# A change to a kernel

A Trainium2 kernel in raw Bass. Each change is traced through the code before it is run; then its result is given, and at the end why.

## The inputs

From the reference program:

~~~python
D_MODEL = 1024
BATCH = 1
SEQ = 1024
DEPTH = 1
RET_HEADS = 4
RET_DK = 128
RET_DV = 256
RET_CHUNK = 128
RET_QK = RET_HEADS * RET_DK
RET_V = RET_HEADS * RET_DV
ROPE_BASE = 10000.0
CONV_WIDTH = 1024
CONV_K = 3
IN_SPLITS = (RET_QK, RET_QK, RET_V, RET_V, CONV_WIDTH, CONV_WIDTH, CONV_WIDTH, D_MODEL, D_MODEL)
IN_WIDTH = 2 * RET_QK + 2 * RET_V + 3 * CONV_WIDTH + 2 * D_MODEL
PEER_HEADS = 8
PEER_NKEYS = 128
PEER_NEXPERTS = PEER_NKEYS * PEER_NKEYS
PEER_QDIM = 256
PEER_HALF = PEER_QDIM // 2
PEER_TOPK = 16
PEER_TOK_BLOCK = 128
PLE_DIM = 256
EPS = 1e-6
kernel_name = "hybrid_retention_shortconv_peer_block"
_drawn_inputs = setup_inputs
def setup_inputs(seed: int = 0) -> dict:
    key = jax.random.key(seed)
    ks = jax.random.split(key, 24)
    f32 = jnp.float32
    nrm = lambda k, shape, scale: jax.random.normal(k, shape, f32) * scale
    return {
        "x": nrm(ks[0], (BATCH, SEQ, D_MODEL), 1.0),
        "p": nrm(ks[1], (DEPTH, BATCH, SEQ, PLE_DIM), 1.0),
        "g_mix": 1.0 + nrm(ks[2], (DEPTH, D_MODEL), 0.01),
        "w_in": nrm(ks[3], (DEPTH, D_MODEL, IN_WIDTH), D_MODEL ** -0.5),
        "conv_w": nrm(ks[4], (DEPTH, CONV_K, CONV_WIDTH), CONV_K ** -0.5),
        "conv_b": nrm(ks[5], (DEPTH, CONV_WIDTH), 0.01),
        "w_ret_up": nrm(ks[6], (DEPTH, RET_V, D_MODEL), RET_V ** -0.5),
        "w_conv_up": nrm(ks[7], (DEPTH, CONV_WIDTH, D_MODEL), CONV_WIDTH ** -0.5),
        "w_out": nrm(ks[8], (DEPTH, D_MODEL, D_MODEL), D_MODEL ** -0.5),
        "g_ffn": 1.0 + nrm(ks[9], (DEPTH, D_MODEL), 0.01),
        "w_peer_q": nrm(ks[10], (DEPTH, D_MODEL, PEER_HEADS * PEER_QDIM), D_MODEL ** -0.5),
        "peer_k1": nrm(ks[11], (DEPTH, PEER_HEADS, PEER_NKEYS, PEER_HALF), PEER_HALF ** -0.5),
        "peer_k2": nrm(ks[12], (DEPTH, PEER_HEADS, PEER_NKEYS, PEER_HALF), PEER_HALF ** -0.5),
        "peer_u": nrm(ks[13], (DEPTH, PEER_NEXPERTS, D_MODEL), D_MODEL ** -0.5),
        "peer_v": nrm(ks[14], (DEPTH, PEER_NEXPERTS, D_MODEL), 0.5),
        "g_ple": 1.0 + nrm(ks[15], (DEPTH, D_MODEL), 0.01),
        "w_ple_proj": nrm(ks[16], (DEPTH, PLE_DIM, D_MODEL), PLE_DIM ** -0.5),
        "w_ple_gate": nrm(ks[17], (DEPTH, D_MODEL, D_MODEL), D_MODEL ** -0.5),
        "g_final": 1.0 + nrm(ks[18], (D_MODEL,), 0.01),
    }
def setup_inputs(seed=0):
    import zlib
    import numpy as np
    out = dict(_drawn_inputs(seed))
    spreads = {}
    factors = {'conv_b': 3.753, 'g_ffn': 2.716, 'g_ple': 8.0, 'g_final': 5.812}
    for name, (base, spread) in spreads.items():
        noise = np.random.default_rng([zlib.crc32(name.encode()), seed]).standard_normal(out[name].shape)
        drawn = base * np.exp(spread * noise) if base else spread * noise
        out[name] = __import__('jax').numpy.asarray(drawn.astype(out[name].dtype))
    for name, factor in factors.items():
        out[name] = (out[name] * factor).astype(out[name].dtype)
    return out
~~~

## The kernel

This version passes the check below. Parts that the changes do not touch are left out, as marked.

~~~python
import collections
from contextlib import ExitStack
import numpy as np
import concourse.bass as bass
from concourse import mybir
F32 = mybir.dt.float32
F32R = mybir.dt.float32r
BF16 = mybir.dt.bfloat16
U32 = mybir.dt.uint32
ALU = mybir.AluOpType
ACT = mybir.ActivationFunctionType
AX_X = mybir.AxisListType.X
P = 128
D = 1024
T = 1024
DC = D // P
HALF = 512
HEADS, DK, DV = 4, 128, 256
CHUNK = 128
NCH = T // CHUNK
PH, NKEYS, TOPK = 8, 128, 16
# ... lines 22 to 42 left out
NS = 3
TS = NS * P
TDN = T - TS
ND = TT - NS
HD = TDN // 2
# ... lines 48 to 57 left out
WIDTH = (TS, TDN)
START = (0, TS)
CHUNKS = (TS // CHUNK, TDN // CHUNK)
FULL = ((0, 0, HALF), (HALF, HALF, HALF))
PARTS = (((0, 0, TS),), ((0, 0, HD), (HALF, HD, HD)))
# ... lines 63 to 93 left out
def row_homes():
    homes, before, turn, last, used = [], [], [], {}, collections.Counter()
    for k in range(DOTS):
        ring = RING if k < due(SHIFT_ROWS) else RING_END if k < A_DOTS else RING_B
        home = min(ring, key=lambda r: last.get(r, -1))
# ... lines 99 to 102 left out
        last[home] = k
# ... lines 104 to 111 left out
        self.uses, self.filled0, self.before = uses, filled, before
# ... lines 113 to 136 left out
class Steps:
    def __init__(self, eng, sem):
        self.eng, self.sem, self.n, self.k = eng, sem, 0, 0
    def mark(self, ins):
        ins.then_inc(self.sem, 1)
        self.n, self.k = self.n + 1, self.k + 1
    def then(self, ins):
        self.mark(ins)
        self.eng.wait_ge(self.sem, self.n)
# ... lines 146 to 153 left out
def build(nc, x_t, p_t, stream, u_rows, v_rows, key_t, gains, conv_c, rope, head_c, shape_c, out_t,
          score_d, act_d, gate_d, res_d):
    with ExitStack() as ctx:
        def sem(name):
            return ctx.enter_context(nc.semaphore(name))
        def psum(name):
            return ctx.enter_context(nc.psum_tensor(name, [P, 2 * HALF], F32))
        base = (nc.sbuf_base + 31) // 32 * 32
        def region(start):
            at = [start]
            def lay(name, shape, dt):
                t = nc.alloc_sbuf_tensor_at(name, shape, dt, offset=at[0])
                size = int(np.prod(shape[1:])) * (2 if dt == BF16 else 4)
                at[0] += (size + 31) // 32 * 32
                return t
# ... lines 169 to 171 left out
        set2 = set1 + 16 * K4
        res0 = set2 + 16 * K4
        ring0 = res0 + 8 * K4
        tmp0 = ring0 + 6 * K4
        const0 = tmp0 + 5 * K4
        lay = region(const0)
        ident = lay("ident", [P, P], F32)
        iota = lay("iota", [P, P], F32)
# ... lines 180 to 186 left out
        lay = region(ring0)
# ... lines 188 to 190 left out
        lay = region(set1)
        a_hi, a_lo = [None] * 2, [None] * 2
        mix_hi, mix_lo = [None] * 2, [None] * 2
        for ps in range(2):
            lay = region(set1)
            a_hi[ps] = lay(f"a_hi{ps}", [P, DC, WIDTH[ps]], F32R)
            a_lo[ps] = lay(f"a_lo{ps}", [P, DC, WIDTH[ps]], F32R)
            lay = region(set2)
            mix_hi[ps] = lay(f"mix_hi{ps}", [P, DC, WIDTH[ps]], F32R)
            mix_lo[ps] = lay(f"mix_lo{ps}", [P, DC, WIDTH[ps]], F32R)
        lay = region(res0)
        res = lay("res", [P, DC, T], F32)
        hot = nc.alloc_sbuf_tensor_at("hot", [P, DC, T], F32, offset=res0)
        nt0, rowb, sg, pbuf, z = [], [], [], [], []
        for k, w in enumerate((TS, TDN, T)):
            lay = region(tmp0)
            nt0.append(lay(f"nt0_{k}", [P, w], F32))
            rowb.append(lay(f"rowb{k}", [P, 4, w], F32))
            if k < 2:
                lay = region(tmp0)
# ... lines 211 to 216 left out
        rows = [nc.alloc_sbuf_tensor_at(f"rows{i}", [P, D], F32, offset=at) for i, at in enumerate(
            [set1 + 40 * 1024 + i * K4 for i in range(6)] + [set2 + 48 * 1024, set2 + 52 * 1024, set2 + 56 * 1024]
            + [tmp0 + i * K4 for i in range(5)])]
        out0 = nc.alloc_sbuf_tensor_at("out0", [P, D], F32, offset=ring0 + 5 * K4)
        kT, qT, swapped, vrow, ktok, vtok, sdec, state, y, g, cos, sin = [], [], [], [], [], [], [], [], [], [], [], []
        for ps in range(2):
            w, n = WIDTH[ps], CHUNKS[ps]
            lay = region(set2)
# ... lines 225 to 234 left out
            lay = region(set2 + 12 * w * 4)
            y.append(lay(f"y{ps}", [P, 2, w], F32))
            g.append(lay(f"g{ps}", [P, 2, w], F32))
        lay = region(set2 + 40 * 1024)
# ... lines 239 to 243 left out
        lay = region(set2 + 48 * 1024)
        atok = [lay(f"atok{t}", [P, D], F32) for t in range(2)]
        s_ix = lay("s_ix", [P, NS, PH, 3 * TOPK], U32)
        lay = region(set2 + 61 * 1024)
        s_gate = lay("s_gate", [P, NS, P], F32)
        s_dot = lay("s_dot", [P, NS, P], F32)
        lay = region(set2 + 30 * 1024)
        keys0 = lay("keys0", [P, 2 * PH, NKEYS], F32)
        lay = region(tmp0 + 12800)
        s_left = lay("s_left", [P, 2, NKEYS], F32)
# ... lines 254 to 256 left out
        atok.append(nc.alloc_sbuf_tensor_at("atok2", [P, D], F32, offset=tmp0 + 4 * K4))
        lay = region(set1 + 40 * 1024)
        sc = lay("sc", [P, NS, 2 * PH, NKEYS], F32)
        lay = region(set1 + 40 * 1024)
# ... lines 261 to 264 left out
        lay = region(set1)
        scores = lay("scores", [P, PH * 2, NKEYS], F32)
        gbuf = [lay(f"gbuf{i}", [P, NKEYS, TB], F32) for i in range(2)]
        lay = region(set1 + 2 * K4)
        qrow1 = lay("qrow1", [P, 2, TDN], F32)
        stage = lay("stage", [P, 2, TDN], F32)
        keys1 = lay("keys1", [P, 2 * PH, NKEYS], F32)
        qrow, keys = [hot[:, 0:2, 0:TS], qrow1], [keys0, keys1]
        lay = region(tmp0)
        eq = lay("eq", [P, PH * TOPK, TOPK], BF16)
        left = lay("left", [P, 2, NKEYS], F32)
        cand = lay("cand", [P, CANDS], F32)
        candl = lay("candl", [P, CANDS], F32)
        v16 = lay("v16", [P, 2, TOPK], F32)
        sel_ix = lay("sel_ix", [P, PH, 3 * TOPK], U32)
        sel_v = lay("sel_v", [P, PH, TOPK], F32)
        pos = [lay(f"pos{i}", [P, PH, TOPK], U32) for i in range(2)]
        picked = lay("picked", [P, 3, P], F32)
        gsum = lay("gsum", [P, PH], F32)
        packed = [lay(f"packed{i}", [P, 3, P], F32) for i in range(2)]
        oh = nc.alloc_sbuf_tensor_at("oh", [P, DC, P], F32, offset=set2 + 40 * 1024)
        actb = nc.alloc_sbuf_tensor_at("actb", [P, 2, TDN], F32, offset=set2 + 56 * 1024)
        v_hi, v_lo, h_hi, h_lo, h32 = [], [], [], [], []
        for u in range(2):
            lay = region(set1 if u == 0 else set2)
            v_hi.append(lay(f"v_hi{u}", [P, EG, D], F32R))
            v_lo.append(lay(f"v_lo{u}", [P, EG, D], F32R))
            h_hi.append(lay(f"h_hi{u}", [P, EG, TDN], F32R))
            h_lo.append(lay(f"h_lo{u}", [P, EG, TDN], F32R))
            h32.append(nc.alloc_sbuf_tensor_at(f"h32_{u}", [P, EG, TDN], F32,
                                               offset=(set1 if u == 0 else set2) + 42 * 1024))
        gate_first = nc.alloc_sbuf_tensor_at("gate_first", [P, NBLK, EG, TB], F32, offset=tmp0)
        v_raw = nc.alloc_sbuf_tensor_at("v_raw", [P, EG, D], F32, offset=set1 + 4 * K4)
        gate_in = nc.alloc_sbuf_tensor_at("gate_in", [P, NBLK, EG, TB], F32, offset=ring0 + 2 * K4)
        lay = region(set2 + 14 * K4)
        p_raw = lay("p_raw", [P, 2, T], F32)
        lay = region(set1)
        ple = lay("ple", [P, DC, T], F32)
        p_hi = lay("p_hi", [P, 2, T], F32R)
        p_lo = lay("p_lo", [P, 2, T], F32R)
        fg = lay("fg", [P, 2, T], F32)
        lay = region(set1 + 12 * K4)
        p_whi = lay("p_whi", [P, 2, D], F32R)
        p_wlo = lay("p_wlo", [P, 2, D], F32R)
        lay = region(set2)
        b_hi = lay("b_hi", [P, DC, T], F32R)
        b_lo = lay("b_lo", [P, DC, T], F32R)
        main = [psum("main0"), psum("main1")]
        scr = [psum("scr0"), psum("scr1")]
        def cols(t, ps):
            return t[:, 0:TS] if ps == 0 else t[:, :].rearrange("p (a n) -> p a n", a=2)[:, :, 0:HD]
        def alike(ap, ps):
            return ap if ps == 0 else ap.rearrange("p (a n) -> p a n", a=2)
        def res_row(c, ps):
            if ps == 2:
                return res[:, c, :]
            at = slice(START[ps], START[ps] + WIDTH[ps])
            return res[:, c, at] if isinstance(c, int) else res[:, bass.ds(c, 1), at].rearrange("p a t -> p (a t)")
        def hot_half(i):
            at = i % 4
            if at < 2:
                return hot[:, 4 * at:4 * at + 4, 0:2 * P].rearrange("p t (a n) -> p a t n", a=2)
            home = hot[:, :, 2 * P:3 * P] if at == 2 else oh[:, :, :]
            return home.rearrange("p (a t) n -> p a t n", a=2)
        def hot_key(i, which, t):
            return hot_half(i)[:, which:which + 1, t:t + 1, :].rearrange("p a t n -> p (a t n)")
# ... lines 331 to 375 left out
        atok_in = sem("atok_in")
        tops_ready = sem("tops_ready")
        exp_done = sem("exp_done")
        picked_ready = sem("picked_ready")
        idx_ready = sem("idx_ready")
        sel_filled = sem("sel_filled")
        sel_drained = sem("sel_drained")
        hot_made = sem("hot_made")
        oh_act = sem("oh_act")
        gates_filled = sem("gates_filled")
        gates_drained = sem("gates_drained")
        rows_in = [sem(f"rows_in{b}") for b in range(len(rows))]
# ... lines 388 to 416 left out
        def _(sp):
# ... lines 418 to 424 left out
            def load_rope(ps):
                for dst, row in ((cos, 0), (sin, 1)):
                    sp.dma_start(dst[ps][:, :], rope[row, :, START[ps]:START[ps] + WIDTH[ps]]).then_inc(rope_in[ps], 16)
# ... lines 428 to 432 left out
            sp.dma_start(iota[:, :], shape_c[1]).then_inc(consts_in, 16)
# ... lines 434 to 459 left out
            for half in range(2):
                at = slice(half * HALF, (half + 1) * HALF)
# ... lines 462 to 466 left out
        def _(pool):
            def split(pair, s, tile, peeled, past_v=False):
# ... lines 469 to 474 left out
                pool.tensor_tensor(w_lo[:, s, :], raw[:, s, :], w_hi[:, s, :].bitcast(F32), ALU.subtract) \
                    .then_inc(tile_split, 1)
            def low_half(s, tile):
                pool.wait_ge(hi_made, tile + 1)
                pool.tensor_tensor(w_lo[:, s, :], raw[:, s, :], w_hi[:, s, :].bitcast(F32), ALU.subtract) \
                    .then_inc(tile_split, 1)
            def out_odd(half, c):
                at = slice(half * HALF, (half + 1) * HALF)
                pool.wait_ge(row_hi, 8 * DC + 2 + DC * half + c + 1)
                pool.tensor_tensor(b_lo[:, c, at], rowb[2][:, c % 4, at], b_hi[:, c, at].bitcast(F32),
                                   ALU.subtract).then_inc(norm_lo[1], 1)
            def odd_rows(norm, first, dst_lo, dst_hi, src, cs=range(1, DC, 2)):
                for c in cs:
                    pool.wait_ge(row_hi, first + c + 1)
                    pool.tensor_tensor(dst_lo[:, c, :], src[:, c % 4, :], dst_hi[:, c, :].bitcast(F32),
                                       ALU.subtract).then_inc(norm_lo[1], 1)
# ... lines 491 to 524 left out
            for tile in range(2 * S1, 2 * B_PAIR):
# ... lines 526 to 534 left out
                if 0 <= first < EG:
                    pool.wait_ge(v_hi_made, first + 1)
                    pool.tensor_tensor(v_lo[0][:, first, :], v_raw[:, first, :], v_hi[0][:, first, :].bitcast(F32),
                                       ALU.subtract).then_inc(v_split, 1)
# ... lines 539 to 548 left out
            for n in range(NE):
                if n >= EG:
                    pool.wait_ge(v_hi_made, n + 1)
                    pool.tensor_tensor(v_lo[n // EG % 2][:, n % EG, :], raw[:, n % 2, :],
                                       v_hi[n // EG % 2][:, n % EG, :].bitcast(F32), ALU.subtract).then_inc(v_split, 1)
# ... lines 554 to 580 left out
        def _(pe):
            def tile_mm(tile, use, s, rhs_hi, rhs_lo, ready=None, norm=None, amid=None, parts=FULL):
                pe.wait_ge(tile_split, tile + 1)
                pe.wait_ge(main_drained[s], use + 1)
                for c in range(DC):
# ... lines 586 to 591 left out
                    for wt, rows in ((w_hi, rhs_hi), (w_hi, rhs_lo), (w_lo, rhs_hi)):
                        for dst, src, n in parts:
                            last = pe.matmul(main[s][:, dst:dst + n],
# ... lines 595 to 599 left out
            def fill(m, name):
                pe.wait_ge(scr_drained[m.slot(name)], m.free(name))
                return scr[m.slot(name)]
            def mean_into(slot, ones, src, w):
                for at in range(0, w, HALF):
                    n = min(HALF, w - at)
# ... lines 606 to 609 left out
            def norm_mean(norm, ps, slot):
                pe.wait_ge(sq_added, DC * (norm + 1))
                mean_into(scr[slot], ones_d, nt2[ps], (TS, TDN, T)[ps]).then_inc(stat_filled, 1)
# ... lines 613 to 618 left out
            def out_part(m, h, ps, e):
                slot = fill(m, f"o{e}")
                for n in range(CHUNKS[ps]):
                    dst = slot[:, n * CHUNK:(n + 1) * CHUNK]
                    crossed = n > 0 or ps == 1
                    last = pe.matmul(dst, vtok[ps][:, n, e * P:(e + 1) * P], sdec[ps][:, n, :],
                                     start=True, stop=not crossed)
                    if crossed:
                        before = state[ps][:, n - 1, e * P:(e + 1) * P] if n else carry[:, h - 1, e * P:(e + 1) * P]
                        last = pe.matmul(dst, before, qT[ps][:, n * CHUNK:(n + 1) * CHUNK], start=False, stop=True)
# ... lines 629 to 674 left out
            def key_scores(h, s, ps):
# ... lines 676 to 678 left out
                for t in range(CHUNKS[ps]):
                    last = pe.matmul(slot[:, t * P:(t + 1) * P], qrow[ps][:, s, t * P:(t + 1) * P],
                                     row_of(keys[ps], 2 * h + s), start=True, stop=True)
# ... lines 682 to 737 left out
            for c in range(DC):
                pe.wait_ge(row_made, DC + c + 1)
                for t, slot in enumerate((scr[0], scr[1], main[0])):
# ... lines 741 to 761 left out
            def quarter(m, half, first=None):
                for w in range(2):
                    pe.wait_ge(oh_act, 2 * m + w + 1)
                    pe.wait_ge(gates_drained, 2 * m + w + 1)
                    if w == 0 and first is not None:
                        pe.wait_ge(sel_drained, first + 1)
                    for k in range(4):
                        last = pe.matmul(scr[1][:, w * HALF + k * P:w * HALF + (k + 1) * P],
                                         hot_key(half + w, 1, k), hot_key(half + w, 0, k), start=True, stop=True)
                    last.then_inc(gates_filled, 1)
            def select(j):
                pe.wait_ge(picked_ready, j + 1)
                pe.wait_ge(gates_drained, 32 * j + 2)
                for k in range(3):
                    last = pe.transpose(scr[1][:, k * P:(k + 1) * P], picked[:, k, :], ident[:, :])
                last.then_inc(sel_filled, 1)
# ... lines 778 to 796 left out
            def group(b, u, ahead_of=lambda dt: None):
                for dt in range(DC):
                    ahead_of(dt)
                    slot = main[dt % 2]
                    pe.wait_ge(b_drained, DC * b + dt + 1)
                    for k in range(EG):
# ... lines 803 to 805 left out
                        for vt, ht in ((v_hi, h_hi), (v_hi, h_lo), (v_lo, h_hi)):
                            for half in range(2):
                                last = pe.matmul(slot[:, half * HALF:half * HALF + HD],
                                                 vt[u][:, k, dt * P:(dt + 1) * P],
                                                 ht[u][:, k, half * HD:(half + 1) * HD],
# ... lines 811 to 818 left out
            def turn_back(t, slot, src):
# ... lines 820 to 822 left out
                for c in range(DC):
                    last = pe.transpose(scr[slot][:, c * P:(c + 1) * P], src[:, c * P:(c + 1) * P], ident[:, :])
# ... lines 825 to 837 left out
            def ple_part(n):
# ... lines 839 to 843 left out
                for c in range(2):
                    col = (n % 4 * 2 + c) * P
                    for wt, pt in ((p_whi, p_hi), (p_whi, p_lo), (p_wlo, p_hi)):
                        for half in range(2):
                            last = pe.matmul(main[s][:, half * HALF:(half + 1) * HALF],
                                             wt[:, n // 4, col:col + P], pt[:, c, half * HALF:(half + 1) * HALF],
# ... lines 850 to 852 left out
            def out_mean(half):
                pe.wait_ge(sq_added, DC * (6 + half))
                at = half * HALF
                pe.matmul(scr[half][:, 0:HALF], ones_d[:, :], nt2[2][:, at:at + HALF], start=True, stop=True) \
# ... lines 857 to 862 left out
            for t in range(2 * DC):
                half, n = divmod(t, DC)
                tile_mm(F_TILE + t, F_MAIN + t // 2, t % 2, b_hi, b_lo, norm=4 + half if n == 0 else None,
                        parts=((0, half * HALF, HALF),))
# ... lines 867 to 870 left out
        def _(act):
# ... lines 872 to 876 left out
            def rough_rstd(ps, slot, done, count):
                act.activation(nt0[ps][:, :], slot[:, 0:(TS, TDN, T)[ps]], ACT.Ln, bias=eps_t[:, 0:1]).then_inc(done, 1)
                act.wait_ge(done, count + 1)
                act.activation(nt0[ps][:, :], nt0[ps][:, :], ACT.Exp, scale=-0.5).then_inc(done, 1)
            def norm_std(norm, ps, slot):
                act.wait_ge(stat_filled, norm + 1)
                rough_rstd(ps, scr[slot], std_done, 2 * norm)
            def hi_rows(dst, norm, ps):
                for c in range(DC):
                    act.wait_ge(row_made, norm * DC + c + 1)
                    act.copy(dst[:, c, :], rowb[ps][:, c % 4, :]).then_inc(row_hi, 1)
            def high_half(tile, pair, s):
                act.wait_ge(raw_in[s], 16 * pair + 16)
                act.wait_ge(tile_done, tile - 1)
                act.copy(w_hi[:, s, :], raw[:, s, :]).then_inc(hi_made, 1)
# ... lines 892 to 909 left out
            def ret_hi(cs, ps):
                for c in cs:
                    act.wait_ge(ret_ready, 8 * ps + 2 * (c // 2) + 3)
                    act.copy(mix_hi[ps][:, c, :], res_row(c, ps)).then_inc(row_hi, 1)
            def head(h, ps, first=False, last=False):
                m = retention_scratch(h, ps)
                tile, heads, w = 2 * S1 * ps + 6 * h, HEADS * ps + h, WIDTH[ps]
                if not first:
                    for e in range(2):
                        act.wait_ge(scr_filled, m.filled(f"o{e}"))
                        act.wait_ge(ret_ready, 2 * heads - 1)
                        act.copy(y[ps][:, e, :], scr[e][:, 0:w]).then_inc(scr_drained[e], 1)
                if last:
                    ret_hi(range(0, 3), ps)
                if not last:
# ... lines 925 to 928 left out
                    act.copy(alike(vrow[ps][:, :], ps), cols(main[0], ps)).then_inc(main_drained[0], 1)
# ... lines 930 to 935 left out
                if not last:
                    act.wait_ge(scr_filled, m.filled("kT"))
                    act.wait_ge(headc_in, 32 * heads + 32)
                    act.activation(ktok[ps][:, :, :].rearrange("p n k -> p (n k)"), scr[1][:, 0:w], ACT.Copy,
                                   scale=headz[:, 0:1]).then_inc(scr_drained[1], 1)
                if not first:
                    act.wait_ge(scr_filled, m.filled("var"))
                    rough_rstd(ps, scr[1], gstd_done, 2 * (heads - 1))
                if not last:
                    act.wait_ge(scr_filled, m.filled("v0"))
                    act.copy(vtok[ps][:, :, 0:P], scr[0][:, 0:w].rearrange("p (n k) -> p n k", n=CHUNKS[ps])) \
                        .then_inc(scr_drained[0], 1)
                    act.wait_ge(tile_done, tile + 4)
                    act.copy(alike(vrow[ps][:, :], ps), cols(main[1], ps)).then_inc(main_drained[1], 1)
                    act.wait_ge(scr_filled, m.filled("v1"))
                    act.copy(vtok[ps][:, :, P:DV], scr[1][:, 0:w].rearrange("p (n k) -> p n k", n=CHUNKS[ps])) \
# ... lines 952 to 955 left out
                    act.activation(alike(g[ps][:, 0, :], ps), cols(main[0], ps), ACT.Sigmoid).then_inc(sig_ready, 1)
                    act.wait_ge(tile_done, tile + 6)
                    act.activation(alike(g[ps][:, 1, :], ps), cols(main[1], ps), ACT.Sigmoid).then_inc(sig_ready, 1)
            def mixers(ps, after_heads):
# ... lines 960 to 970 left out
                def gate(tile, merged):
                    act.wait_ge(tile_done, tile + 1)
                    act.wait_ge(merged_done, merged)
                    act.activation(alike(sg[ps][:, :], ps), cols(main[0], ps), ACT.Sigmoid) \
                        .then_inc(main_drained[0], 1)
                done = 3 * DC * ps
                if ps == 0:
                    with act.Fori(0, DC) as n:
                        gate(2 * (base + M1_PAIR + n), done + n + 1)
                else:
                    for n in range(DC):
                        gate(2 * (base + M1_PAIR + n), done + n + 1)
# ... lines 983 to 990 left out
                with act.Fori(0, DC // 2) as i:
                    for k in range(2):
# ... lines 993 to 995 left out
                        act.copy(alike(sg[ps][:, :], ps), cols(main[k], ps)).then_inc(main_drained[k], 1)
# ... lines 997 to 1000 left out
                        act.copy(row_of(mix_hi[ps], 2 * i + k), z[ps][:, :]).then_inc(z_hi, 1)
                with act.Fori(0, DC) as n:
                    gate(2 * (base + M2_PAIR + n), done + 2 * DC + n + 1)
# ... lines 1004 to 1006 left out
                for c in range(DC):
                    act.wait_ge(merged_done, done + 2 * DC + c + 2)
                    act.copy(a_hi[ps][:, c, :], res_row(c, ps)).then_inc(row_hi, 1)
# ... lines 1010 to 1022 left out
                act.dma_start(keys[ps][:, :, :], key_t).then_inc(keys_in, 16)
                hi_rows(mix_hi[ps], norm, ps)
            def query(h, s, ps):
                act.wait_ge(tile_done, 2 * (S1 * ps + Q_PAIR + h) + s + 1)
                act.copy(alike(qrow[ps][:, s, :], ps), cols(main[s], ps)).then_inc(main_drained[s], 1)
# ... lines 1028 to 1031 left out
            for cs in (slice(0, 2), slice(2, DC)):
                act.dma_start(kept[:, cs, :], res[:, cs, 0:TS]).then_inc(res_st[cs.start // 2], 16)
            act.wait_ge(row_turned, DC)
            for t, slot in ((2, main[0]), (0, scr[0]), (1, scr[1])):
                act.copy(atok[t][:, :], slot[:, :]).then_inc(atok_saved, 1)
            act.wait_ge(res_st[0], 16)
            def scores_in(h, s):
                m = query_scratch(h, 0)
                act.wait_ge(scr_filled, m.filled(f"s{s}"))
                act.copy(sc[:, :, 2 * h + s, :], scr[1][:, 0:TS].rearrange("p (t n) -> p t n", t=NS)) \
# ... lines 1042 to 1044 left out
            def norm_hi(c):
                if 0 <= c < DC:
                    act.wait_ge(row_made, 2 * DC + c + 1)
                    act.copy(a_hi[1][:, c, :], rowb[1][:, c % 4, :]).then_inc(row_hi, 1)
# ... lines 1049 to 1073 left out
            def tokens_up():
# ... lines 1075 to 1077 left out
                act.copy(scr[1][:, :], atok[0][:, :]).then_inc(atok_in, 1)
                act.copy(scr[0][:, :], atok[1][:, :]).then_inc(atok_in, 1)
            mixers(1, tokens_up)
            def scores_out(h, s):
# ... lines 1082 to 1086 left out
                act.copy(stage[:, s, :], scr[1][:, 0:TDN]).then_inc(scr_drained[1], 1)
# ... lines 1088 to 1098 left out
            scores_out(PH - 1, 1)
            def softmax(n, values):
                act.wait_ge(tops_ready, n + 1)
                act.activation(values[:, :, :], values[:, :, :], ACT.Exp).then_inc(exp_done, 1)
            def load_scores(j):
                act.dma_start(scores[:, :, :], score_d[j].rearrange("p h n -> p h n")).then_inc(score_in, 16)
            for s in range(2):
                act.wait_ge(score_st[s], 16 * PH + 16)
            load_scores(1)
            def gelu(e):
                s = e % 2
                act.wait_ge(tile_done, 2 * A_PAIR + e + 1)
                act.wait_ge(act_st[s], 16 * (e // 2) + 16)
                act.activation(actb[:, s, :].rearrange("p (a t) -> p a t", a=2),
                               main[s][:, :].rearrange("p (a t) -> p a t", a=2)[:, :, 0:HD], ACT.Gelu) \
# ... lines 1114 to 1116 left out
            def weigh_hots(m):
                j, q = divmod(m, 16)
                for w in range(2):
                    act.wait_ge(hot_made, 2 * m + w + 1)
                    for k in range(4):
                        col = 8 * q + 4 * w + k
                        key = hot_key(2 * m + w, 0, k)
                        ins = act.activation(key, key, ACT.Copy, scale=packed[j % 2][:, 2, col:col + 1])
                    ins.then_inc(oh_act, 1)
            def gates_out(m):
                block = m // 4
                buf = gbuf[block % 2]
                if m % 4 == 0:
                    act.wait_ge(gate_st[block % 2], 16 * (block // 2) + 16)
                for w in range(2):
                    at = 8 * (m % 4) + 4 * w
                    act.wait_ge(gates_filled, 2 * m + w + 3)
                    act.copy(buf[:, :, at:at + 4].rearrange("p e t -> p t e"),
                             scr[1][:, w * HALF:(w + 1) * HALF].rearrange("p (t e) -> p t e", t=4)) \
# ... lines 1136 to 1146 left out
            def load_gates(b, dst):
                act.dma_start(dst[:, :, :, :].rearrange("p b e t -> p b (e t)"),
                              gate_d[:, :, EG * b:EG * (b + 1), :].rearrange("b p e t -> p b (e t)")) \
                    .then_inc(gate_ins, 16)
            def v_cast(n):
                b, k = divmod(n, EG)
                act.wait_ge(raw_in[n % 2], 16 * (B_PAIR + (n - EG) // 2) + 16)
                act.copy(v_hi[b % 2][:, k, :], raw[:, n % 2, :]).then_inc(v_hi_made, 1)
            def h_cast(b, k):
                act.wait_ge(h32_ready, EG * b + k + 1)
                act.copy(h_hi[b % 2][:, k, :], h32[b % 2][:, k, :]).then_inc(hhi_ready, 1)
            swap_at = min(m for m in range(16 * ND) if due(2 * S1 + tile_of(m) - 1) > 2 * P)
            for e in range(NE):
# ... lines 1160 to 1167 left out
                if 0 <= j < ND:
                    if k in QUARTERS:
                        gates_out(16 * j + QUARTERS.index(k))
                    if k + 1 in QUARTERS:
                        q = QUARTERS.index(k + 1)
                        weigh_hots(16 * j + q)
                        if 16 * j + q == swap_at:
                            act.wait_ge(dot_done, 2 * P)
                            act.copy(scr[0][:, :], atok[2][:, :]).then_inc(atok_in, 1)
# ... lines 1177 to 1198 left out
                if NE - EG - 3 <= e < NE - 3:
                    k = e - (NE - EG - 3)
                    act.wait_ge(v_raw_in, 16 * EG)
                    act.copy(v_hi[0][:, k, :], v_raw[:, k, :]).then_inc(v_hi_made, 1)
# ... lines 1203 to 1211 left out
            act.dma_start(res[:, :, 0:TS], kept).then_inc(res_in, 16)
            for b in range(NGRP - 1):
                act.wait_ge(b_filled, DC * b + 8)
                if b == 5:
                    act.wait_ge(dot_done, UDOTS + P)
                    act.copy(out0[:, :], scr[0][:, :]).then_inc(s_out, 1)
                if b == TURN_AT - 1:
                    act.wait_ge(dot_done, UDOTS + 2 * P)
                    act.copy(rows[13][:, :], scr[1][:, :]).then_inc(s_out, 1)
# ... lines 1221 to 1230 left out
            act.copy(rows[9][:, :], scr[0][:, :]).then_inc(s_out, 1)
# ... lines 1232 to 1234 left out
            for c in range(2):
                act.wait_ge(p_in[c], 16)
                act.copy(p_hi[:, c, :], p_raw[:, c, :]).then_inc(row_hi, 1)
            def ple_out(n):
# ... lines 1239 to 1243 left out
                act.copy(ple[:, n, :], main[s][:, :]).then_inc(main_drained[s], 1)
# ... lines 1245 to 1248 left out
            def row_std(half):
                n0 = nt0[2][:, half * HALF:(half + 1) * HALF]
                act.activation(n0, scr[0][:, half * HALF:(half + 1) * HALF], ACT.Ln, bias=eps_t[:, 0:1]) \
                    .then_inc(std_done, 1)
                act.wait_ge(std_done, 2 * (4 + half) + 1)
                act.activation(n0, n0, ACT.Exp, scale=-0.5).then_inc(std_done, 1)
            def row_of_b(k):
                half, c = divmod(k, DC)
                at = slice(half * HALF, (half + 1) * HALF)
                act.wait_ge(row_made, 4 * DC + k + 1)
                act.copy(b_hi[:, c, at], rowb[2][:, c % 4, at]).then_inc(row_hi, 1)
# ... lines 1260 to 1269 left out
            def out_std(half):
                at = slice(half * HALF, (half + 1) * HALF)
                n0 = nt0[2][:, at]
                act.wait_ge(stat_filled, 6 + half)
                act.activation(n0, scr[half][:, 0:HALF], ACT.Ln, bias=eps_t[:, 0:1]).then_inc(std_done, 1)
                act.wait_ge(std_done, 2 * (6 + half) + 1)
                act.activation(n0, n0, ACT.Exp, scale=-0.5).then_inc(std_done, 1)
            for t in range(2 * DC):
                half, n = divmod(t, DC)
                at, s = slice(half * HALF, (half + 1) * HALF), t % 2
                act.wait_ge(tile_done, F_TILE + t + 1)
                act.wait_ge(f_added, t + 1)
                act.activation(fg[:, s, 0:HALF], main[s][:, 0:HALF], ACT.Sigmoid).then_inc(main_drained[s], 1)
                act.wait_ge(f_added, t + 3)
                act.wait_ge(sq_added, 5 * DC + t - 1)
                act.activation(sqb[2][:, s, 0:HALF], res[:, n, at], ACT.Square).then_inc(sq_done, 1)
# ... lines 1286 to 1292 left out
        def _(dve):
# ... lines 1294 to 1312 left out
            def norm_rstd(norm, ps, slot):
                newton(ps, scr[slot], std_done, 2 * norm + 2, stat_drained, norm + 1)
            def norm_rows(norm, ps, first, which, dst_lo, dst_hi, spare=lambda: None):
# ... lines 1316 to 1324 left out
                for c in range(0, DC, 2):
# ... lines 1326 to 1328 left out
                    dve.tensor_tensor(dst_lo[:, c, :], rowb[ps][:, c % 4, :], dst_hi[:, c, :].bitcast(F32),
                                      ALU.subtract).then_inc(norm_lo[0], 1)
# ... lines 1331 to 1405 left out
            def pick_places(ix, at):
                settled()
                places = ix[:, :, 2 * TOPK:3 * TOPK]
                row, col = at[0][:, :, :], at[1][:, :, :]
# ... lines 1410 to 1490 left out
            def rotary(ps, dst, s):
# ... lines 1492 to 1494 left out
                dve.tensor_copy(w[64:128], cols(main[s], ps)[0:64]).then_inc(main_drained[s], 1)
            def rotary_end(ps, dst):
                steps.then(dve.tensor_tensor(swapped[ps][:, :], swapped[ps][:, :], sin[ps][:, :], ALU.mult))
                dve.tensor_tensor(dst[:, :], dst[:, :], swapped[ps][:, :], ALU.add).then_inc(kq_ready, 1)
# ... lines 1499 to 1503 left out
            def head(h, ps, first=False, last=False):
# ... lines 1505 to 1544 left out
                if not first:
# ... lines 1546 to 1550 left out
                    newton(ps, scr[1], gstd_done, 2 * heads, scr_drained[1], m.drained("var"))
# ... lines 1552 to 1557 left out
                if not last:
# ... lines 1559 to 1565 left out
                    for n in range(3 + ps):
                        kv = scr[0][:, n * DV:(n + 1) * DV]
                        held = row_of(carry, h)
                        dst = held if ps == 0 and n == 2 else state[ps][:, n, :]
                        if n == 0 and ps == 0:
                            ins = dve.tensor_copy(dst, kv)
                        else:
                            ins = dve.scalar_tensor_tensor(dst, state[ps][:, n - 1, :] if n else held, headz[:, 1:2],
                                                           kv, ALU.mult, ALU.add)
                        if n == 2 + ps:
                            ins.then_inc(scr_drained[0], 1)
                            dve.wait_ge(scr_drained[0], m.drained("kv"))
                            dve.sem_inc(states_ready, 1)
                        else:
                            steps.then(ins)
                    if ps and h < HEADS - 1:
                        rank_some(5)
            def mixers(ps, spare):
# ... lines 1584 to 1597 left out
                def gated(n):
# ... lines 1599 to 1602 left out
                    dve.tensor_tensor(alike(res_row(n, ps), ps), cols(main[1], ps), alike(sg[ps][:, :], ps),
# ... lines 1604 to 1607 left out
                def conv(i):
                    for k in range(2):
# ... lines 1610 to 1617 left out
                        if ps:
                            steps.then(dve.tensor_copy(pb[:, 0:2], row_of(conv_end, j)))
# ... lines 1620 to 1622 left out
                        dve.tensor_tensor(alike(pb[:, 2:WIDTH[ps] + 2], ps), cols(main[s_ch], ps),
# ... lines 1624 to 1628 left out
                        if ps == 0:
                            steps.then(dve.tensor_copy(row_of(conv_end, j), pb[:, w:w + 2]))
                        steps.then(dve.tensor_scalar(zs[:, :], pb[:, 2:w + 2], c_of(2), c_of(3), ALU.mult, ALU.add))
                        steps.then(dve.scalar_tensor_tensor(zs[:, :], pb[:, 1:w + 1], c_of(1), zs[:, :],
                                                            ALU.mult, ALU.add))
                        steps.then(dve.scalar_tensor_tensor(zs[:, :], pb[:, 0:w], c_of(0), zs[:, :],
# ... lines 1635 to 1637 left out
                        dve.tensor_tensor(alike(zs[:, :], ps), cols(main[s_cb], ps), alike(zs[:, :], ps), ALU.mult) \
# ... lines 1639 to 1642 left out
                        dve.tensor_tensor(row_of(mix_lo[ps], j), zs[:, :], row_of(mix_hi[ps], j).bitcast(F32),
                                          ALU.subtract).then_inc(z_used, 1)
                        spare(2 * C_PAIR + 6 * i + 3 * k + 2)
                def merge(n):
# ... lines 1647 to 1652 left out
                    dve.tensor_tensor(alike(sg[ps][:, :], ps), cols(main[1], ps), alike(sg[ps][:, :], ps), ALU.mult) \
                        .then_inc(main_drained[1], 1)
                    dve.wait_ge(main_drained[1], pair + 2)
                    steps.then(dve.tensor_tensor(r, r, sg[ps][:, :], ALU.add))
# ... lines 1657 to 1659 left out
                def add_out(i):
                    norm = 1 + 2 * ps
                    for s in range(2):
# ... lines 1663 to 1666 left out
                        dve.tensor_tensor(alike(r, ps), cols(main[s], ps), alike(r, ps), ALU.add) \
# ... lines 1668 to 1704 left out
                steps.then(dve.memset(nt2[ps][:, :], 0.0))
# ... lines 1706 to 1719 left out
            def rank_first(h):
                m = query_scratch(h, 1)
                dve.wait_ge(scr_drained[1], m.drained("s1"))
                for part, _ in enumerate(rank((stage[:, 0, 0:P], stage[:, 1, 0:P]), v16, left, cand, candl,
                                              lambda a, at: sel_ix[:, h, a * TOPK + at:a * TOPK + at + 8],
                                              lambda at: sel_v[:, h, at:at + 8])):
                    if part == 2:
# ... lines 1727 to 1733 left out
                    rank_first(h)
            def hots(m, w):
                j, q = divmod(m, 16)
                cs = slice(8 * q + 4 * w, 8 * q + 4 * w + 4)
                if m:
                    dve.wait_ge(gates_filled, 2 * m + w - 1)
                dve.tensor_tensor(hot_half(2 * m + w),
                                  iota[:, :].unsqueeze(1).unsqueeze(1).to_broadcast([P, 2, 4, NKEYS]),
                                  packed[j % 2][:, 0:2, cs].unsqueeze(3).to_broadcast([P, 2, 4, NKEYS]),
                                  ALU.is_equal).then_inc(hot_made, 1)
            def unpack(j):
                dve.wait_ge(sel_filled, j + 1)
                if j >= 2:
                    dve.wait_ge(oh_act, 32 * (j - 1))
                    dve.wait_ge(hot_made, 32 * (j - 1))
                steps.then(dve.tensor_copy(packed[j % 2][:, :, :].rearrange("p a t -> p (a t)"), scr[1][:, 0:3 * P]))
                dve.sem_inc(sel_drained, 1)
            def rank_dense(j, h):
                return rank((scores[:, 2 * h, :], scores[:, 2 * h + 1, :]), v16, left, cand, candl,
                            lambda a, at: sel_ix[:, h, a * TOPK + at:a * TOPK + at + 8],
                            lambda at: sel_v[:, h, at:at + 8])
            def pick_keys(half):
                hs = slice(PH // 2 * half, PH // 2 * (half + 1))
# ... lines 1757 to 1778 left out
            rows_of(1)
            pick_keys(1)
            rows_of(2)
            pick_rest(NS)
            rows_of(LEAD - 1)
            unpack(0)
            for w in range(2):
                hots(0, w)
            for j in range(ND):
                parts = rank_block(j + 1) if j + 1 < ND else iter(())
                if j + 1 < ND:
                    dve.wait_ge(score_in, 16 * j + 16)
# ... lines 1791 to 1823 left out
            def lo_of_group(b, k):
                u = b % 2
                dve.wait_ge(hhi_ready, EG * b + k + 1)
                dve.tensor_tensor(h_lo[u][:, k, :], h32[u][:, k, :], h_hi[u][:, k, :].bitcast(F32), ALU.subtract) \
                    .then_inc(h_ready, 1)
            def drain(b, dt):
                r = res[:, dt, TS:T].rearrange("p (a t) -> p a t", a=2)
                dve.wait_ge(b_filled, DC * b + dt + 1 + 8)
                dve.tensor_tensor(r, main[dt % 2][:, :].rearrange("p (a t) -> p a t", a=2)[:, :, 0:HD], r, ALU.add) \
                    .then_inc(b_drained, 1)
            def add_sparse(t):
# ... lines 1835 to 1837 left out
                dve.tensor_tensor(r, scr[(1, 1, 0)[t]][:, :].rearrange("p (c t) -> p c t", c=DC), r, ALU.add) \
# ... lines 1839 to 1859 left out
            def p_low(c):
                dve.wait_ge(row_hi, 8 * DC + c + 1)
                dve.tensor_tensor(p_lo[:, c, :], p_raw[:, c, :], p_hi[:, c, :].bitcast(F32), ALU.subtract) \
# ... lines 1863 to 1873 left out
            def half_rstd(turn, half, mean):
                at = slice(half * HALF, (half + 1) * HALF)
# ... lines 1876 to 1879 left out
                steps.then(dve.tensor_tensor(n2, n0, n0, ALU.mult))
                dve.wait_ge(stat_drained, turn + half + 1)
                steps.then(dve.tensor_tensor(n2, n2, n1, ALU.mult))
                steps.then(dve.scalar_tensor_tensor(n0, n2, 1.5, n0, ALU.add, ALU.mult))
            def half_row(half, c):
                at = slice(half * HALF, (half + 1) * HALF)
# ... lines 1886 to 1889 left out
            def half_low(half, c):
                at = slice(half * HALF, (half + 1) * HALF)
                dve.wait_ge(row_hi, 8 * DC + 2 + DC * half + c + 1)
                dve.tensor_tensor(b_lo[:, c, at], rowb[2][:, c % 4, at], b_hi[:, c, at].bitcast(F32),
                                  ALU.subtract).then_inc(norm_lo[0], 1)
            half_rstd(4, 0, scr[0][:, 0:HALF])
# ... lines 1896 to 1903 left out
            half_rstd(4, 1, scr[0][:, HALF:2 * HALF])
            for q in norm_lo:
                dve.wait_ge(q, 4 * 5)
            steps.then(dve.memset(nt2[2][:, 0:HALF], 0.0))
            def out_row(half, c):
                at = slice(half * HALF, (half + 1) * HALF)
                dve.scalar_tensor_tensor(res[:, c, at], res[:, c, at], gain[:, 3, c:c + 1], nt0[2][:, at],
                                         ALU.mult, ALU.mult).then_inc(out_ready, 1)
            for t in range(2 * DC):
                half, n = divmod(t, DC)
                at, s = slice(half * HALF, (half + 1) * HALF), t % 2
                dve.wait_ge(main_drained[s], F_MAIN + t // 2 + 2)
                steps.then(dve.tensor_tensor(fg[:, s, 0:HALF], fg[:, s, 0:HALF], ple[:, n, at], ALU.mult))
                dve.tensor_tensor(res[:, n, at], res[:, n, at], fg[:, s, 0:HALF], ALU.add).then_inc(f_added, 1)
                dve.wait_ge(sq_done, 5 * DC + t + 1)
                dve.wait_ge(sq_added, 5 * DC + t)
                dve.tensor_tensor(nt2[2][:, at], nt2[2][:, at], sqb[2][:, s, 0:HALF], ALU.add).then_inc(sq_added, 1)
# ... lines 1921 to 1927 left out
                if t == DC - 2:
                    for q in norm_lo:
                        dve.wait_ge(q, 4 * 6)
                    steps.then(dve.memset(nt2[2][:, HALF:2 * HALF], 0.0))
                if t == DC + 3:
                    half_rstd(6, 0, scr[0][:, 0:HALF])
# ... lines 1934 to 1936 left out
            half_rstd(6, 1, scr[1][:, 0:HALF])
# ... lines 1938 to 1942 left out
def shape_constants():
    f = np.float32
    half = DK // 2
    inv = (f(10000.0) ** (-np.arange(half, dtype=f) / f(half))).astype(f)
    ang = (np.arange(T, dtype=f)[None, :] * inv[:, None]).astype(f)
    cos, sin = np.cos(ang).astype(f), np.sin(ang).astype(f)
    rope = np.stack([np.concatenate([cos, cos]), np.concatenate([-sin, sin])])
    scale = f(DK) ** f(-0.5)
# ... lines 1951 to 1954 left out
    for h in range(HEADS):
        lg = log_gamma[h]
        head[h, :, 0:CHUNK] = np.where(diff >= 0, np.exp(lg * np.where(diff >= 0, diff, f(0))), f(0)) * scale
# ... lines 1958 to 1962 left out
def kernel(x, p, g_mix, w_in, conv_w, conv_b, w_ret_up, w_conv_up, w_out, g_ffn, w_peer_q, peer_k1,
# ... lines 1964 to 1987 left out
    keys = np.stack([a(peer_k1)[0], a(peer_k2)[0]], 1)
# ... lines 1989 to 2002 left out
    ins = [nc.dram_tensor(k, v.shape, F32, kind="ExternalInput").ap() for k, v in arrays.items()]
# ... lines 2004 to 2011 left out
~~~

## The check

Each version is built for the chip and then run in the instruction-level simulator with its race detector on. The run must end, and the outputs must be finite and agree with the reference within bounds. A version can fail by a data race, a semaphore race, a deadlock, NaN or inf, wrong values, a read of memory that it has not written, or a refusal by the build. The simulator fills memory that was never written with NaN and refuses most reads of bytes that still belong to an earlier tile. The race detector takes semaphore waits and drains, with what follows from them, as order. Queue order serves between TensorE's matmuls and transposes, except in the row-tile case below; on another engine it does not order a compute instruction's write after an earlier compute instruction's read, whatever the distance. It also counts as data races, when nothing orders them, two engines on one PSUM bank and 32-partition quadrant, reads included; two matmuls from different row tiles of one tiling mode into one bank and quadrant; and two Pool instructions in which different Q7 cores both read or both write the same 16 partitions, the cores being counted from each operand's start partition. A wait on an engine's compute instruction covers its earlier compute instructions. Most reads of SBUF or PSUM bytes last written under another tensor's name are refused, padding included.

## Change 1, to the kernel above

~~~diff
--- before.py
+++ after.py
@@ -311,6 +311,7 @@
         b_lo = lay("b_lo", [P, DC, T], F32R)
         main = [psum("main0"), psum("main1")]
         scr = [psum("scr0"), psum("scr1")]
+        iota_ps = main[0][:, HD:HD + NKEYS]
         def cols(t, ps):
             return t[:, 0:TS] if ps == 0 else t[:, :].rearrange("p (a n) -> p a n", a=2)[:, :, 0:HD]
         def alike(ap, ps):
@@ -379,6 +380,7 @@
         picked_ready = sem("picked_ready")
         idx_ready = sem("idx_ready")
         sel_filled = sem("sel_filled")
+        iota_up = sem("iota_up")
         sel_drained = sem("sel_drained")
         hot_made = sem("hot_made")
         oh_act = sem("oh_act")
@@ -1102,6 +1104,7 @@
                 act.activation(values[:, :, :], values[:, :, :], ACT.Exp).then_inc(exp_done, 1)
             def load_scores(j):
                 act.dma_start(scores[:, :, :], score_d[j].rearrange("p h n -> p h n")).then_inc(score_in, 16)
+            act.copy(iota_ps, iota[:, :]).then_inc(iota_up, 1)
             for s in range(2):
                 act.wait_ge(score_st[s], 16 * PH + 16)
             load_scores(1)
@@ -1738,7 +1741,7 @@
                 if m:
                     dve.wait_ge(gates_filled, 2 * m + w - 1)
                 dve.tensor_tensor(hot_half(2 * m + w),
-                                  iota[:, :].unsqueeze(1).unsqueeze(1).to_broadcast([P, 2, 4, NKEYS]),
+                                  iota_ps.unsqueeze(1).unsqueeze(1).to_broadcast([P, 2, 4, NKEYS]),
                                   packed[j % 2][:, 0:2, cs].unsqueeze(3).to_broadcast([P, 2, 4, NKEYS]),
                                   ALU.is_equal).then_inc(hot_made, 1)
             def unpack(j):
@@ -1782,6 +1785,7 @@
             pick_rest(NS)
             rows_of(LEAD - 1)
             unpack(0)
+            dve.wait_ge(iota_up, 1)
             for w in range(2):
                 hots(0, w)
             for j in range(ND):
~~~

### Trace

1. Hunks in order:
 - `iota_ps = main[0][:, HD:HD + NKEYS]` names a slice of PSUM tensor `main0`.
 - `iota_up` is a new semaphore.
 - `act.copy(iota_ps, iota[:, :]).then_inc(iota_up, 1)` goes on ACT, after `scores_out(PH - 1, 1)` and the defs, before the `score_st` waits.
 - `hots` reads `iota_ps` in place of SBUF `iota`.
 - `dve.wait_ge(iota_up, 1)` goes after `unpack(0)`, before `hots(0, 0)`.

2. Geometry. T=1024, NS=3, TS=384, TDN=640, HD=320. `main0` is [128, 1024] F32, 4 KiB per partition, two 2 KiB banks of 512 columns. `iota_ps` covers columns 320..447, bytes 1280..1791, wholly in the first bank. It adds no space. Dense tiles use `PARTS[1] = ((0, 0, HD), (HALF, HD, HD))`, columns 0..319 and 512..831. So the bytes of `iota_ps` are not overwritten by them, but columns 0..319 lie in the same bank, and an output on all 128 partitions covers all four quadrants.

3. Do those matmuls destroy the copied values? The Trainium skill's PSUM page says a first matmul clears written bits over the bank, not data; bytes it does not write stay readable by VectorE. `gelu` and `drain` read only `[:, :, 0:HD]` of each half, so they never take iota for a result. Values hold: this closes as no wrong value by itself.

4. Operand rules. The ACT copy is F32 SBUF to F32 PSUM, 4-byte, aligned. `hots` has one PSUM tensor input, `iota_ps`, and `packed` in SBUF; output `hot_half` is SBUF. One PSUM input is allowed for VectorE. The broadcast adds zero steps only. Legal.

5. Writer before reader. `iota_up` goes 0 to 1 once; DVE waits for 1 before `hots(0, 0)`, so the copy is ordered before every `hots`. One incrementer, one wait: no semaphore ambiguity. `iota` itself comes from `sp.dma_start(iota[:, :], shape_c[1]).then_inc(consts_in, 16)`; whether ACT waited on `consts_in` is in left-out lines, so nothing rests on it.

6. Does anything keep PE out of the bank while ACT copies? The preceding drain of `main[0]` is `query(h, 0, 1)`'s `act.copy(...).then_inc(main_drained[s], 1)`. `tile_mm` waits only for `tile_split` and `main_drained[s]` before its first matmul as printed. After the last query's drain of slot 0, the first dense A tile may write `main[0][:, 0:320]`; the new copy comes later on ACT and raises only `iota_up`, which PE never awaits in the diff. In the other direction, ACT's first printed wait for that tile is `tile_done` in `gelu(0)`, after the copy. So ACT writing columns 320..447 and PE writing columns 0..319 of one bank are not ordered by the printed lines.

7. Does anything keep PE out while DVE runs `hots`? For m=0: `unpack(0)` waits `sel_filled` >= 1, then `hots(0, 0)` and `hots(0, 1)` run. PE, after `select(0)`, next meets `hots` through `oh_act` in `quarter(0)`: `pe.wait_ge(oh_act, 1)`. Dense tile matmuls issued between carry no wait on `hot_made` or `oh_act`; even tiles go to `main[0]`.

8. A middle trip, m=20, j=1, q=4, w=0. `hots` waits `gates_filled` >= 39, i.e. the first half of quarter 19. From there until `quarter(20)` waits `oh_act` >= 41, PE is free to run tile work; `main_drained` comes from `gelu`, which drains the matmul result. Could ACT's order help, since `weigh_hots` waits `hot_made` before later drains? That can hold back a tile two turns on in the same slot, whose use waits for the drain, but not a tile whose slot was already drained. Exact spacing in `QUARTERS` and the `gelu` call are left out, yet the waits seen give no order between each of these reads and the `main[0]` matmuls alongside.

9. Last trip, m=79: `hots` waits `gates_filled` >= 157 and 158, then again reads the bank with A tiles still being computed under the same `tile_mm` waits. Same exposure. The former read was of SBUF, where no bank rule applied.

10. Also ACT against DVE: `gelu(e)` for even e reads `main[0]`, both halves, so ACT reads the same bank as DVE's `hots`. The PSUM page counts reads against reads of ScalarE and VectorE as a collision; `hots` waits for no `gelu`, and `gelu`'s printed waits name neither `hot_made` nor anything from `hots`.

11. Weighing. Values, operand rules and `iota_up` hold. The fault is the shared bank: disjoint columns do not help, since the check counts two engines in one bank and quadrant. First met is the ACT copy beside the first A tile, then, over some 160 `hots` reads, DVE beside PE and ACT. Some order may hide in omitted lines for one of these pairs, hardly for all. The forecast is a data race by PSUM bank conflict.

Verdict before the run: it fails with a data race (chance of passing: 4 in 100).

### Result

The version failed with a data race.

~~~text
PsumBankConflict: PSUM bank conflict (core 0): Activation WRITE(main0) and the earlier PE WRITE(main0) both use PSUM bank 0, partitions 0-31, and nothing orders them: the earlier instruction is PE instruction #7965 and engine Activation is only synchronized with PE instructions through #7946.
Prior Instruction I-8556 :  PE Matmult out=[dt.float32@main0_set:[[1024, 128], [1, 320]]] in=[dt.float32r@mix_hi1_67_set+1920:[[5120, 128], [1, 320]], dt.float32r@w_hi_59_set+384:[[2048, 128], [1, 128]]] start_tensor_calc=False stop_tensor_calc=False tile_size=(128, 128) tile_position=(0, 0) 
Current Instruction I-19800 : ACT TensorCopy out=[dt.float32@main0_set+320:[[1024, 128], [1, 128]]] in=[dt.float32@iota_50_set:[[128, 128], [1, 128]]]  update:S[iota_up]++1
~~~

## Trying a fix

Step 6 found it: the Activation write at `main0_set+320` is the `iota_ps` copy, unordered after PE #7965, known only through #7946. Steps 7 to 10 extend it to `hots`. A repair needs a bank whose existing waits exclude both engines; half `w` of `scr[1]` is one.

~~~diff
--- before.py
+++ after.py
@@ -312,5 +312,5 @@
         main = [psum("main0"), psum("main1")]
         scr = [psum("scr0"), psum("scr1")]
-        iota_ps = main[0][:, HD:HD + NKEYS]
+        iota_ps = [scr[1][:, w * HALF:w * HALF + NKEYS] for w in range(2)]
         def cols(t, ps):
             return t[:, 0:TS] if ps == 0 else t[:, :].rearrange("p (a n) -> p a n", a=2)[:, :, 0:HD]
@@ -381,5 +381,4 @@
         idx_ready = sem("idx_ready")
         sel_filled = sem("sel_filled")
-        iota_up = sem("iota_up")
         sel_drained = sem("sel_drained")
         hot_made = sem("hot_made")
@@ -1105,5 +1104,4 @@
             def load_scores(j):
                 act.dma_start(scores[:, :, :], score_d[j].rearrange("p h n -> p h n")).then_inc(score_in, 16)
-            act.copy(iota_ps, iota[:, :]).then_inc(iota_up, 1)
             for s in range(2):
                 act.wait_ge(score_st[s], 16 * PH + 16)
@@ -1741,6 +1739,8 @@
                 if m:
                     dve.wait_ge(gates_filled, 2 * m + w - 1)
+                dve.wait_ge(gates_drained, 2 * m + w + 1)
+                steps.then(dve.tensor_copy(iota_ps[w], iota[:, :]))
                 dve.tensor_tensor(hot_half(2 * m + w),
-                                  iota_ps.unsqueeze(1).unsqueeze(1).to_broadcast([P, 2, 4, NKEYS]),
+                                  iota_ps[w].unsqueeze(1).unsqueeze(1).to_broadcast([P, 2, 4, NKEYS]),
                                   packed[j % 2][:, 0:2, cs].unsqueeze(3).to_broadcast([P, 2, 4, NKEYS]),
                                   ALU.is_equal).then_inc(hot_made, 1)
@@ -1786,5 +1786,4 @@
             rows_of(LEAD - 1)
             unpack(0)
-            dve.wait_ge(iota_up, 1)
             for w in range(2):
                 hots(0, w)
~~~

`gates_drained` at `2 * m + w + 1` puts the refill after ACT's read of that bank. PE overwrites it only after `oh_act`, hence after `hot_made`; `unpack` precedes the first refill of each block. `steps.then` orders refill and read. The new risk is a deadlock: the `hots` calls inside the loop are left out, and one placed before dots that ACT awaits through `dot_done` at `swap_at` would block. A pass is somewhat likelier than not. Chance of passing: 62 in 100.

The patched version deadlocked.

~~~text
DeadlockException: Deadlock detected!
simulate(): machine quiescent with 7 timeline(s) still parked — deadlock:
  Core 0: PL waits for DVE, DVE waits for ACT, ACT waits for PE, PE waits for PL.
  The program has branches, so an instruction said to be still to come may never run.
  Core 0: PL is stuck at I-2910 (RegisterMove, just before kernel.py:507): dot_done (Sem192) is 458 and must be >= 459. DVE I-28160 (TensorScalarPtr, kernel.py:1484) would add 1, but comes 6 instructions after I-28150, where DVE is stuck; 309 more instructions would add to it.
  Core 0: DVE is stuck at I-28150 (TensorCopy, kernel.py:1742): gates_drained (Sem174) is 150 and must be >= 151. ACT I-21796 (TensorCopy, kernel.py:1135) would add 1, but comes 5 instructions after I-21788, where ACT is stuck; 11 more instructions would add to it.
[cut]
~~~

### A second try, on top of the first

The run shows no bank conflict; the first patch fell short in its order. DVE stands in `hots` at `gates_drained` 150 of 151. As 151 = 2 * 75 + 0 + 1, that is m=75, w=0, waiting until ACT drains quarter 74. ACT waits for PE, PE for the Pool engine, and PL for `dot_done` 459, while DVE's dot that raises it comes 6 instructions after the stuck one. The rest is cut. The added wait `2 * m + w + 1` closed this cycle. A repair can let DVE refill and read one quarter earlier, when quarter m-2 is drained, and hold PE's quarter m-1 until that read ends. At q=0 `select` and `unpack` already give the order, so the last quarter of a block must be let through. A separate semaphore counts this without testing `m` in `quarter`.

~~~diff
--- before.py
+++ after.py
@@ -383,4 +383,5 @@
         sel_drained = sem("sel_drained")
         hot_made = sem("hot_made")
+        iota_read = sem("iota_read")
         oh_act = sem("oh_act")
         gates_filled = sem("gates_filled")
@@ -765,4 +766,5 @@
                     pe.wait_ge(oh_act, 2 * m + w + 1)
                     pe.wait_ge(gates_drained, 2 * m + w + 1)
+                    pe.wait_ge(iota_read, 2 * m + w + 1)
                     if w == 0 and first is not None:
                         pe.wait_ge(sel_drained, first + 1)
@@ -1739,5 +1741,5 @@
                 if m:
                     dve.wait_ge(gates_filled, 2 * m + w - 1)
-                dve.wait_ge(gates_drained, 2 * m + w + 1)
+                dve.wait_ge(gates_drained, 2 * m + w + (-1 if q else 1))
                 steps.then(dve.tensor_copy(iota_ps[w], iota[:, :]))
                 dve.tensor_tensor(hot_half(2 * m + w),
@@ -1745,4 +1747,10 @@
                                   packed[j % 2][:, 0:2, cs].unsqueeze(3).to_broadcast([P, 2, 4, NKEYS]),
                                   ALU.is_equal).then_inc(hot_made, 1)
+                dve.wait_ge(hot_made, 2 * m + w + 1)
+                if q:
+                    dve.sem_inc(iota_read, 1)
+                if q == 15 and w == 1:
+                    dve.sem_inc(iota_read, 1)
+                    dve.sem_inc(iota_read, 1)
             def unpack(j):
                 dve.wait_ge(sel_filled, j + 1)
~~~

For m=75 the DVE wait falls to 149, and 150 was reached, so the dots can follow. Each block raises `iota_read` by 30 + 2 = 32, matching its 16 quarters. The waits on `hot_made` also order a refill after the previous read. The new risk is on PE: quarter m now needs `hots` of m+1, whose calls are left out and may likely sit behind work that awaits that quarter. A pass is more likely than not. Chance of passing: 69 in 100.

The patched version passed the check.

The pass confirms that `hots` can read iota from PSUM; no chip ran it. It cures the fault: each half of `scr[1]` passes between engines by waits. One fill becomes 160 DVE refills from SBUF, and quarter m, except the last of each block, waits for `hots` of m+1. "whose existing waits exclude both engines" is false, both patches added waits. The calls of `quarter`, and those of `hots` inside the loop, are in left-out lines, so only the run shows that the added waits close no cycle.

## Why change 1 failed

The deciding rule comes from the check and the Trainium skill's PSUM page alike: order is owed per bank and quadrant, and disjoint columns do not help. Before the change `hots` read SBUF, where no bank rule applies, and `tile_mm` on PE and `query` on ACT pass `main[0]` between them through `tile_done` and `main_drained`.

The deadlock in the first try has a rule of its own. An added wait must not await work that itself depends on later instructions of the waiting engine. The first patch made DVE wait for the drain of quarter m-1 ahead of dots on which that drain depended. The patched version lets it wait for quarter m-2, except at the first quarter of a block, and moves the remaining hold to PE.

A chip is exposed to the first fault too: per that page overlapping accesses raise `PSUM_COLLISION`, and colliding ACT or DVE writes are mostly dropped. Whether these overlap there is not run.

The trace in hindsight. Step 6 decided it, with the pair that the message names; step 2 supplied the shared bank.

Step 8 is false: "i.e. the first half of quarter 19". `gates_out(m)` waits for 2m + w + 3 after a half that is number 2m + w + 1, so the count must start at 2. Value 39 is then the first half of quarter 18 (36 + 1 + 2).

Steps 7 to 10, PE or ACT against DVE, rest partly on left-out call order and `QUARTERS`. No run reported those pairs on `main[0]`: the first stopped earlier, and the later versions keep iota in `scr[1]`. They stay likely and unconfirmed.

To carry over. When a constant is parked in unused columns of a PSUM tensor, check that every other engine's access to that bank and quadrant is ordered with both the fill and each read; disjoint columns give no protection. Then check that the waits added for this order close no cycle.
